# A change to a kernel

A Trainium2 kernel in raw Bass. Each change is traced through the code before it is run; then its result is given, and at the end why.

## The inputs

From the reference program:

~~~python
D_MODEL = 1024
BATCH = 1
SEQ = 512
DEPTH = 1
DEC_BATCH = 8
DEC_SEQ = 1
PAST_LEN = 4096
PAGE_SIZE = 128
D_A = D_MODEL
D_B = D_MODEL
D_C = D_MODEL
K_A = 3
K_B = 31
CHUNK = 128
C_GROUPS = 8
C_HEAD = D_C // C_GROUPS
N_BRANCH = 3
SPLIT_WIDTHS = (D_A, D_A, D_A, D_B, D_B, D_C, D_C, N_BRANCH * D_MODEL)
D_IN_TOTAL = 3 * D_A + 2 * D_B + 2 * D_C + N_BRANCH * D_MODEL
N_EXPERTS = 16
N_EXPERT_GROUPS = 4
EXPERTS_PER_GROUP = N_EXPERTS // N_EXPERT_GROUPS
TOP_K = 2
D_EXPERT = D_MODEL // 2
ALPHA = (2 * DEPTH) ** 0.25
BETA = (8 * DEPTH) ** -0.25
LN_EPS = 1e-5
kernel_name = 'parallel_conv_chunkmlp_moe_decode_step'
_drawn_inputs = setup_inputs
def setup_inputs(seed: int = 0) -> dict:
    key = jax.random.key(seed)
    ks = iter(jax.random.split(key, 40))
    f32 = jnp.float32
    def nrm(shape, scale):
        return jax.random.normal(next(ks), shape, f32) * scale
    return {
        'x_prompt': nrm((BATCH, SEQ, D_MODEL), 1.0),
        'x_sample': nrm((DEC_BATCH, DEC_SEQ, D_MODEL), 1.0),
        'state_conv_a': nrm((DEPTH, DEC_BATCH, K_A - 1, D_A), 1.0),
        'state_conv_b': nrm((DEPTH, DEC_BATCH, K_B - 1, D_B), 1.0),
        'w_in': nrm((DEPTH, D_MODEL, D_IN_TOTAL), D_MODEL ** -0.5),
        'conv_a_w': nrm((DEPTH, K_A, D_A), K_A ** -0.5),
        'w_a_out': nrm((DEPTH, D_A, D_MODEL), BETA * D_A ** -0.5),
        'conv_b_w': nrm((DEPTH, K_B, D_B), K_B ** -0.5),
        'conv_b_bias': nrm((DEPTH, D_B), 0.02),
        'norm_b_g': 1.0 + nrm((DEPTH, D_B), 0.1),
        'norm_b_b': nrm((DEPTH, D_B), 0.02),
        'w_b_out': nrm((DEPTH, D_B, D_MODEL), BETA * D_B ** -0.5),
        'v_norm_g': 1.0 + nrm((DEPTH, D_C), 0.1),
        'v_norm_b': nrm((DEPTH, D_C), 0.02),
        'w_spatial': nrm((DEPTH, C_GROUPS, CHUNK, CHUNK), CHUNK ** -0.5),
        'b_spatial': 1.0 + nrm((DEPTH, C_GROUPS, CHUNK), 0.1),
        'w_c_out': nrm((DEPTH, D_C, D_MODEL), BETA * D_C ** -0.5),
        'w_o': nrm((DEPTH, D_MODEL, D_MODEL), BETA * D_MODEL ** -0.5),
        'ln1_g': 1.0 + nrm((DEPTH, D_MODEL), 0.1),
        'ln1_b': nrm((DEPTH, D_MODEL), 0.02),
        'router_w': nrm((D_MODEL, N_EXPERTS), D_MODEL ** -0.5),
        'router_b': nrm((N_EXPERTS,), 0.01),
        'expert_w_gate': nrm((DEPTH, N_EXPERTS, D_MODEL, D_EXPERT), D_MODEL ** -0.5),
        'expert_w_up': nrm((DEPTH, N_EXPERTS, D_MODEL, D_EXPERT), D_MODEL ** -0.5),
        'expert_w_down': nrm((DEPTH, N_EXPERTS, D_EXPERT, D_MODEL), BETA * D_EXPERT ** -0.5),
        'ln2_g': 1.0 + nrm((DEPTH, D_MODEL), 0.1),
        'ln2_b': nrm((DEPTH, D_MODEL), 0.02),
    }
def setup_inputs(seed=0):
    import zlib
    import numpy as np
    out = dict(_drawn_inputs(seed))
    spreads = {}
    factors = {'norm_b_b': 8.0, 'v_norm_b': 2.778, 'ln2_b': 2.816, 'conv_b_bias': 3.829}
    for name, (base, spread) in spreads.items():
        noise = np.random.default_rng([zlib.crc32(name.encode()), seed]).standard_normal(out[name].shape)
        drawn = base * np.exp(spread * noise) if base else spread * noise
        out[name] = __import__('jax').numpy.asarray(drawn.astype(out[name].dtype))
    for name, factor in factors.items():
        out[name] = (out[name] * factor).astype(out[name].dtype)
    return out
~~~

## The kernel

This version passes the check below. Parts that the changes do not touch are left out, as marked.

~~~python
from contextlib import ExitStack
import concourse.bass as bass
from concourse import mybir
F32 = mybir.dt.float32
F32R = mybir.dt.float32r
BF16 = mybir.dt.bfloat16
I32 = mybir.dt.int32
ALU = mybir.AluOpType
ACT = mybir.ActivationFunctionType
AX = mybir.AxisListType
P = 128
D = 1024
KB = D // P
TP, TS = 512, 8
T = TP + TS
HALF = T // 2
NTB = 5
KA, KC = 3, 31
# ... lines 19 to 25 stand in the diff
R_CONVB, R_CONVA, R_BIAS, R_NBG, R_NBB, R_VG, R_VB, R_L1G, R_L1B, R_STA = 0, 31, 34, 35, 36, 37, 38, 39, 40, 41
NROWS = R_STA + 2 * TS
N_S1 = 0
N_GA = N_S1 + 6 * KB
# ... lines 30 to 33 left out
N_END = N_WO + KB
ROUNDS = [("rows", 1), ("xs", 0), ("sb0", 1), ("sb1", 0), ("ws0", 1), ("ws1", 0),
# ... lines 36 to 43 stand in the diff
class Tally:
    def __init__(self, eng, sem, start=0):
        self.eng, self.sem, self.base, self.n, self.var = eng, sem, start, 0, None
# ... lines 47 to 52 left out
    def wait(self, lag=0):
        self.eng.wait_ge(self.sem, self.value(lag))
# ... lines 55 to 59 left out
def rep(ap, axis, n):
    v = ap.unsqueeze(axis)
    shape = list(v.shape)
    shape[axis] = n
    return v.to_broadcast(shape)
def build(nc, x_prompt, x_sample, state_conv_a, state_conv_b, w_in, conv_a_w, w_a_out, conv_b_w, conv_b_bias,
          norm_b_g, norm_b_b, w_b_out, v_norm_g, v_norm_b, w_spatial, b_spatial, w_c_out, w_o, ln1_g, ln1_b,
# ... lines 67 to 73 stand in the diff
    c_out_v = w_c_out[0].rearrange("(k p) n -> p k n", p=P)
    o_v = w_o[0].rearrange("(k p) n -> p k n", p=P)
# ... lines 76 to 78 left out
    with ExitStack() as ctx:
        U = KB * T * 4
        base = (nc.sbuf_base + 31) // 32 * 32
# ... lines 82 to 89 left out
        def place(name, where, shape, dt=F32, plus=0):
            return nc.alloc_sbuf_tensor_at(name, shape, dt, offset=at[where] + plus)
        def sb(name, shape, dt=F32):
            size = 1
            for n in shape[1:]:
                size *= n
            region(name, size * (2 if dt == BF16 else 4))
            return place(name, name, shape, dt)
        def sem(name):
            return ctx.enter_context(nc.semaphore(name))
        p_hi, p_lo = place("p_hi", "P_HI", [P, KB, T], F32R), place("p_lo", "P_LO", [P, KB, T], F32R)
        q_hi, q_lo = place("q_hi", "Q_HI", [P, KB, T], F32R), place("q_lo", "Q_LO", [P, KB, T], F32R)
        x_hi, x_lo = place("x_hi", "X_HI", [P, KB, T], F32R), place("x_lo", "X_LO", [P, KB, T], F32R)
        cb = place("cb", "CB", [P, KB, T])
# ... lines 104 to 107 left out
        sq = place("sq", "Q_LO", [P, KB, T])
        sq_h = place("sq_h", "V", [P, KB, T])
# ... lines 110 to 118 left out
        sb_t = place("sb_t", "Q_LO", [P, KB, TS, KC - 1])
        w_gate = [place("w_gate0", "P_HI", [P, KB, EF]), place("w_gate1", "Q_HI", [P, KB, EF])]
# ... lines 121 to 140 stand in the diff
        w00 = sb("w00", [P, KB])
        ws_t = sb("ws_t", [P, KB, P])
        ident = sb("ident", [P, P])
        mean_w = sb("mean_w", [P, P])
        tail_b = sb("tail_b", [P, KB, 38])
        tail_a = sb("tail_a", [P, KB, 10])
        samp_b = sb("samp_b", [P, KB, TS])
# ... lines 148 to 153 stand in the diff
        tri = sb("tri", [P, P], BF16)
        ones_b = sb("ones_b", [P, P], BF16)
        id_cols = sb("id_cols", [P, NTB, 2], BF16)
        probs, oh1, oh2, t1, t2, posm = (place(f"router{i}", "b_pad", [P, NTB, E], plus=i * NTB * E * 4) for i in range(6))
        e_off, c4 = sb("e_off", [P, NTB, E]), sb("c4", [P, NTB, E])
        mb = sb("mb", [P, NTB, E], BF16)
# ... lines 160 to 168 stand in the diff
        pr = [ctx.enter_context(nc.psum_tensor(f"pr{i}", [P, 2, 512], F32)) for i in range(2)]
        work = [ctx.enter_context(nc.psum_tensor(f"work{i}", [P, 2, 512], F32)) for i in range(2)]
# ... lines 171 to 177 left out
        evacuated = sem("evacuated")
        gated = sem("gated")
# ... lines 180 to 186 stand in the diff
        v_ready = sem("v_ready")
        tails_ready = sem("tails_ready")
# ... lines 189 to 191 left out
        a_split, b_split, c_split, merged_split = sem("a_split"), sem("b_split"), sem("c_split"), sem("merged_split")
        conv_done = sem("conv_done")
        b_normed, b_sig = sem("b_normed"), sem("b_sig")
        spatial_read = sem("spatial_read")
        pos_read = sem("pos_read")
        h_pre = sem("h_pre")
        h_ready = sem("h_ready")
        h_tok_ready = sem("h_tok_ready")
        h_stored = sem("h_stored")
# ... lines 201 to 211 left out
        class Pass:
            def __init__(self, tag):
                self.onehot_ready, self.ids_mm, self.ids_ready = sem(tag + "onehot"), sem(tag + "ids_mm"), sem(tag + "ids_ready")
                self.gathered = [sem(tag + "gathered0"), sem(tag + "gathered1")]
                self.turned, self.hs_t_ready = sem(tag + "turned"), sem(tag + "hs_t")
# ... lines 217 to 220 left out
                self.silu_ready, self.u_ready, self.y_ready = sem(tag + "silu"), sem(tag + "u"), sem(tag + "y_ready")
                self.stored = [sem(tag + "stored0"), sem(tag + "stored1")]
        first, further = Pass("first_"), Pass("more_")
# ... lines 224 to 230 stand in the diff
        READ.update({f"ht{b}": (h_tok_ready, b + 1) for b in range(NTB)})
        def work_wait(eng, name):
            if BEFORE[name]:
                eng.wait_ge(*READ[BEFORE[name]])
# ... lines 235 to 238 left out
        def _(sp):
# ... lines 240 to 248 left out
            def pairs(n0, gate, out_v):
                with sp.Fori(0, KB) as o:
                    load(0, o * 2 + n0, in_v, o * P + gate)
                    load(1, o * 2 + (n0 + 1), out_v, o * P)
# ... lines 253 to 263 left out
            def expert_load(ps, s, e, which):
                dst, src, k, sems = {"gate": (w_gate, gate_v, KB, ps.gate_in), "up": (w_up, up_v, KB, ps.up_in),
                                     "down": (w_down, down_v, FB, ps.down_in)}[which]
                sp.dma_start(dst[s][:], src[:, bass.ds(e * k, k), :]).then_inc(sems[s], 16)
            def expert_pass(ps, row0, n0, ready):
                for s in range(2):
                    if s < len(ready):
                        ready[s]()
                    for which in ("gate", "up", "down"):
                        expert_load(ps, s, s, which)
                if ready:
# ... lines 275 to 281 stand in the diff
                        t = e + n0
                        for which, done in (("gate", ps.gate_done), ("up", ps.up_done), ("down", ps.down_done)):
                            sp.wait_ge(done, t + 1)
                            expert_load(ps, s, e + 2, which)
                        store(s, e, t)
                for s in range(2):
                    store(s, E - 2 + s, n0 + E - 2 + s)
# ... lines 289 to 293 left out
            def h_out():
                for b in range(NTB):
                    n = P if b < 4 else TS
                    sp.wait_ge(h_tok_ready, b + 1)
                    sp.dma_start(h_rows[b * P:b * P + n, :], h_tok[0:n, b, :]).then_inc(h_stored, 16)
            sp.sem_inc(first.stored[0], 16)
            sp.sem_inc(first.stored[1], 16)
            expert_pass(first, 0, 0, [slot0_free, slot1_free, h_out])
# ... lines 302 to 312 stand in the diff
            with sp.Else():
# ... lines 314 to 325 left out
        def _(pool):
# ... lines 327 to 337 left out
            def lower(slot, n):
                pool.wait_ge(w_rounded, n + 1)
                pool.tensor_tensor(w_lo[:, slot], raw[:, slot], w_hi[:, slot].bitcast(F32), ALU.subtract).then_inc(w_split, 1)
# ... lines 341 to 345 left out
            chain.wait()
            pool.affine_select(out=tri[:], in_=tri[:], compare_op=ALU.is_ge, fill=0.0, base=-1,
# ... lines 348 to 361 stand in the diff
                    t = e + n0
# ... lines 363 to 365 left out
                    pool.indirect_dma_start(out=hs[:, e % 2, :], out_offset=None, in_=h_rows,
                                            in_offset=bass.IndirectOffsetOnAxis(ap=ids[:, e:e + 1], axis=0)).then_inc(ps.gathered[e % 2], 16)
            pool.wait_ge(h_stored, 16 * NTB)
            gathers(first, 0)
            def finish(table):
                pool.wait_ge(y_read, 1)
                pool.wait_ge(slots_ready, 2)
                def fetch(b):
                    n = P if b < 4 else TS
                    for dst, slot in ((y_a, slot_a), (y_b, slot_b)):
                        pool.indirect_dma_start(out=dst[0:n, b % 2, :], out_offset=None, in_=table,
                                                in_offset=bass.IndirectOffsetOnAxis(ap=slot[0:n, b:b + 1], axis=0)).then_inc(y_in[b % 2], 16)
                fetch(0)
                fetch(1)
                for b in range(NTB):
                    n = P if b < 4 else TS
                    pool.wait_ge(normed, b + 1)
                    pool.tensor_tensor(fin[0:n, b % 2, :], fin[0:n, b % 2, :], ln2_rows[0:n, 0, :], ALU.mult).then_inc(fin_g, 1)
# ... lines 384 to 396 stand in the diff
            for view, r, k in ((conv_b_w[0], R_CONVB, KC), (conv_a_w[0], R_CONVA, KA), (conv_b_bias, R_BIAS, 1), (norm_b_g, R_NBG, 1),
                               (norm_b_b, R_NBB, 1), (v_norm_g, R_VG, 1), (v_norm_b, R_VB, 1), (ln1_g, R_L1G, 1), (ln1_b, R_L1B, 1),
# ... lines 399 to 436 left out
            def gate_pairs(n0, m0, count, with_b=False):
                with act.Fori(0, count // 2) as i:
                    for b in range(2):
                        mm = i * 2 + (m0 + b)
                        for s in range(2):
                            n = i * 4 + (n0 + 2 * b + s)
                            next_w(s, i * 2 + (n0 // 2 + b), n)
                            if s == 0:
                                act.wait_ge(gated, mm + 26)
                            evacuate(n, pr[s], halves(ev[2 * b + s][:]), ACT.Copy if s else ACT.Sigmoid)
                        if with_b:
                            act.wait_ge(b_normed, i * 2 + (b + 1))
                            act.activation(sig_b[:, bass.ds(i * 2 + b, 1), :], cb[:, bass.ds(i * 2 + b, 1), :], ACT.Sigmoid).then_inc(b_sig, 1)
# ... lines 450 to 463 left out
            def root(name, k):
                act.wait_ge(round_done, DONE[name])
                if k:
# ... lines 467 to 474 stand in the diff
                act.activation(vt[:, c, :].rearrange("p (h t) -> p h t", h=2), work[TILE[f"vt{c}"]][:], ACT.Copy).then_inc(vt_ready, 1)
            for i, (name, k) in enumerate((("tailB", 38), ("tailA", 10), ("tailV", 8))):
                act.wait_ge(round_done, DONE[name])
                act.activation(tails[0:k, i, :].rearrange("p (h t) -> p h t", h=2), work[TILE[name]][0:k], ACT.Copy).then_inc(tails_ready, 1)
# ... lines 479 to 484 left out
            singles(N_U, 8, 8)
# ... lines 486 to 492 stand in the diff
                n = P if b < 4 else TS
                act.wait_ge(round_done, DONE[f"ht{b}"])
                act.activation(h_tok[0:n, b, :].rearrange("p (h t) -> p h t", h=2), work[TILE[f"ht{b}"]][0:n], ACT.Copy).then_inc(h_tok_ready, 1)
            act.wait_ge(proj_done, 2 + N_END)
            act.dma_start(ln2_rows[:, 0, :], ln2_g[0].partition_broadcast(P)).then_inc(late_in, 16)
# ... lines 498 to 512 stand in the diff
                    for s in range(2):
                        expert(ps, s, i * 2 + s + n0, i + i0, True)
                for s in range(2):
                    expert(ps, s, n0 + (E - 2 + s), i0 + (E // 2 - 1), s == 0)
            act.sem_inc(first.hs_t_ready, 1)
            act.sem_inc(first.y_ready, 1)
# ... lines 519 to 525 stand in the diff
                    expert_pass(further, q * E, q * (E // 2))
# ... lines 527 to 540 left out
        def _(pe):
# ... lines 542 to 573 left out
            def project(slot, n, hi, lo):
                pe.wait_ge(w_split, n + 3)
                pe.wait_ge(evacuated, n + 1)
                for k in range(KB):
                    for w, x in ((w_hi, hi), (w_hi, lo), (w_lo, hi)):
                        for h in range(2):
                            mm = pe.matmul(pr[slot][:, h, 0:HALF], w[:, slot, k, :], x[:, k, h * HALF:(h + 1) * HALF],
                                           start=(k == 0 and w is w_hi and x is hi), stop=(k == KB - 1 and w is w_lo))
                mm.then_inc(proj_done, 1)
# ... lines 583 to 591 stand in the diff
                    project(r % 2, j * 6 + r, x_hi, x_lo)
            def pairs(n0, count, hi, lo, ready):
                with pe.Fori(0, count) as o:
                    project(0, o * 2 + n0, x_hi, x_lo)
                    pe.wait_ge(ready, KB)
                    project(1, o * 2 + (n0 + 1), hi, lo)
            def singles(n0, hi, lo):
# ... lines 599 to 615 stand in the diff
                for g in range(KB):
                    mm = pe.transpose(work[TILE[f"vt{c}"]][:, g // 4, g % 4 * P:(g % 4 + 1) * P], v[:, g, c * P:(c + 1) * P], ident[:])
                mm.then_inc(round_done, 1)
            for name, src in (("tailB", tail_b[:]), ("tailA", tail_a[:]), ("tailV", v[:, :, TP:T])):
                work_wait(pe, name)
# ... lines 621 to 625 left out
            for q in range(4):
                work_wait(pe, f"sp{q}")
                for i in range(2):
                    g = 2 * q + i
                    for c in range(4):
                        mm = pe.matmul(work[TILE[f"sp{q}"]][:, i, c * P:(c + 1) * P], vt[:, c, g * P:(g + 1) * P], ws_t[:, g, :],
                                       start=True, stop=True)
                mm.then_inc(round_done, 1)
            singles(N_U, x_hi, x_lo)
            pairs(N_GC, KB, q_hi, q_lo, c_split)
# ... lines 636 to 652 stand in the diff
                n = P if b < 4 else TS
                work_wait(pe, f"ht{b}")
                for k in range(KB):
                    mm = pe.transpose(work[TILE[f"ht{b}"]][0:n, k // 4, k % 4 * P:(k % 4 + 1) * P], m[:, k, b * P:b * P + n], ident[:])
                mm.then_inc(round_done, 1)
            pe.wait_ge(mb_ready, 1)
# ... lines 659 to 669 stand in the diff
                    pe.wait_ge(ps.y_ready, n0 + 1)
                    for s in range(2):
# ... lines 672 to 684 stand in the diff
                for h, (w, landed, done) in enumerate(((w_gate, ps.gate_in, ps.gate_done), (w_up, ps.up_in, ps.up_done))):
# ... lines 686 to 692 stand in the diff
                    turn(ps, 1 - s, t + 1, use + s)
                pe.wait_ge(ps.down_in[s], use * 16 + 16)
                pe.wait_ge(ps.u_ready, t + 1)
# ... lines 696 to 702 stand in the diff
                find_ids(ps, n0)
                turn(ps, 0, n0, i0)
                with pe.Fori(0, E // 2 - 1) as i:
                    for s in range(2):
                        expert(ps, s, i * 2 + s + n0, i + i0, True)
                for s in range(2):
                    expert(ps, s, n0 + (E - 2 + s), i0 + (E // 2 - 1), s == 0)
# ... lines 710 to 716 stand in the diff
                    expert_pass(further, q * E, q * (E // 2))
# ... lines 718 to 721 left out
        def _(dve):
            chain = Tally(dve, dve_chain)
            last = [chain]
            def do(ins, tally=chain):
                tally.inc(ins)
                last[0] = tally
            def settle():
                last[0].wait()
# ... lines 730 to 736 stand in the diff
            to_var, to_scale, to_fin = (Tally(dve, s) for s in (var_ready, scale_ready, fin_ready))
            def col(k, r):
                return par[:, bass.ds(k * NROWS + r, 1)]
            def blk(t, k, a=0, b=T):
                return t[:, bass.ds(k, 1), a:b].rearrange("p o t -> p (o t)")
# ... lines 742 to 771 left out
            def branches(j):
# ... lines 773 to 786 left out
                dve.wait_ge(evacuated, j * 6 + (5 + 3))
                settle()
                do(dve.tensor_tensor(acc_a[:], acc_a[:], ev[4][:], ALU.mult), gates)
                settle()
                do(dve.tensor_copy(blk(p_hi, j), acc_a[:]))
# ... lines 792 to 804 stand in the diff
            settle()
            looped = ((chain, 39), (gates, 3), (to(a_split), 1), (to(conv_done), 1))
# ... lines 807 to 812 left out
            def centre(name, z):
                dve.wait_ge(round_done, DONE[name])
                for h in range(2):
                    part = z[:, :, h * HALF:(h + 1) * HALF]
                    do(dve.tensor_tensor(part, part, rep(work[TILE[name]][:, h, 0:HALF], 1, KB), ALU.subtract),
# ... lines 818 to 824 stand in the diff
                do(dve.reciprocal(std[:], std[:]))
                settle()
                do(dve.tensor_tensor(z[:], z[:], rep(std[:], 1, KB), ALU.mult), to(std_used))
                settle()
            def affine(z, k, g, b, tally):
                do(dve.tensor_scalar(z[:, k, :], z[:, k, :], col(k, g), col(k, b), ALU.mult, ALU.add), tally)
            def merge(n0, o, b, how):
                dve.wait_ge(evacuated, o * 2 + (n0 + 1 + 3))
                gate, prod = ev[2 * b], ev[2 * b + 1]
                if how == "first":
                    do(dve.tensor_tensor(blk(m, o), gate[:], prod[:], ALU.mult), gates)
                    return
                do(dve.tensor_tensor(gate[:], gate[:], prod[:], ALU.mult))
                settle()
                do(dve.tensor_tensor(blk(m, o), blk(m, o), gate[:], ALU.add), gates)
                if how == "last":
                    settle()
                    split(blk(m, o), blk(q_hi, o), blk(q_lo, o), to(merged_split))
            def split(z, hi, lo, tally):
                do(dve.tensor_copy(hi, z))
# ... lines 845 to 862 stand in the diff
            for q in range(4):
                dve.wait_ge(round_done, DONE[f"sp{q}"])
# ... lines 865 to 902 left out
            for i in range(KB):
                dve.wait_ge(evacuated, N_WO + i + 3)
# ... lines 905 to 915 stand in the diff
            over_e = lambda t: rep(t[:], 2, E)
            def step(ins, tally=chain):
                do(ins, tally)
                settle()
# ... lines 920 to 927 stand in the diff
            step(dve.tensor_reduce(s_sum[:], probs[:], AX.X, ALU.add))
            step(dve.reciprocal(s_sum[:], s_sum[:]))
# ... lines 930 to 953 left out
            do(dve.tensor_tensor(s_w1[:], s_w1[:], s_sum[:], ALU.mult))
# ... lines 955 to 979 stand in the diff
            hot, cast, us = Tally(dve, first.onehot_ready), Tally(dve, first.ids_ready, 2), Tally(dve, first.u_ready)
            dve.sem_inc(first.ids_ready, 2)
# ... lines 982 to 984 left out
            for oh, out in ((oh1, slot_a), (oh2, slot_b)):
# ... lines 986 to 988 left out
                do(dve.tensor_reduce(s_slot[:], t2[:], AX.X, ALU.add))
# ... lines 990 to 1001 stand in the diff
                more = Tally(dve, more_posm)
# ... lines 1003 to 1009 stand in the diff
                        t.leave(PASSES - 1)
# ... lines 1011 to 1016 left out
            def combine(b):
# ... lines 1018 to 1026 stand in the diff
                step(dve.bn_aggr(agg[0:n, s, 0:2], stats[0:n, s].rearrange("p h c -> p (h c)")), to_var)
                dve.wait_ge(std2_ready, b + 1)
# ... lines 1029 to 1060 left out
~~~

## The check

Each version is built for the chip and then run in the instruction-level simulator with its race detector on. The run must end, and the outputs must be finite and agree with the reference within bounds. A version can fail by a data race, a semaphore race, a deadlock, NaN or inf, wrong values, a read of memory that it has not written, or a refusal by the build. The simulator fills memory that was never written with NaN and refuses most reads of bytes that still belong to an earlier tile. The race detector takes semaphore waits and drains, with what follows from them, as order. Queue order serves between TensorE's matmuls and transposes, except in the row-tile case below; on another engine it does not order a compute instruction's write after an earlier compute instruction's read, whatever the distance. It also counts as data races, when nothing orders them, two engines on one PSUM bank and 32-partition quadrant, reads included; two matmuls from different row tiles of one tiling mode into one bank and quadrant; and two Pool instructions in which different Q7 cores both read or both write the same 16 partitions, the cores being counted from each operand's start partition. A wait on an engine's compute instruction covers its earlier compute instructions. Most reads of SBUF or PSUM bytes last written under another tensor's name are refused, padding included.

## Change 1, to the kernel above

~~~diff
--- before.py
+++ after.py
@@ -19,7 +19,8 @@
 E, EF = 16, 512
 FB = EF // P
 GROUPS, PER_GROUP = 4, 4
-PASSES = 5
+C = 96
+PASSES = -(-T // C)
 ALPHA = 2.0 ** 0.25
 EPS = 1e-5
 A_BG, A_CG, A_H, B_VAL, B_GATE, C_U, C_V, G_A, G_B, G_C = (D * i for i in range(10))
@@ -36,8 +37,8 @@
           ("meanV", 0), ("varV", 0), ("meanB", 1), ("varB", 0),
           ("vt0", 1), ("vt1", 0), ("vt2", 1), ("vt3", 0), ("tailB", 1), ("tailA", 0), ("tailV", 1),
           ("sp0", 0), ("sp1", 1), ("sp2", 0), ("sp3", 1),
-          ("meanH", 0), ("varH", 0), ("logits", 1), ("ht0", 0), ("ht1", 1), ("ht2", 0), ("ht3", 1), ("ht4", 0),
-          ("pos", 1)]
+          ("meanH", 0), ("varH", 1), ("logits", 0), ("ht0", 1), ("ht1", 0), ("ht2", 1), ("ht3", 0), ("ht4", 1),
+          ("pos", 0)]
 DONE = {name: i + 1 for i, (name, _) in enumerate(ROUNDS)}
 TILE = dict(ROUNDS)
 BEFORE = {name: next((n for n, t in reversed(ROUNDS[:i]) if t == tile), None) for i, (name, tile) in enumerate(ROUNDS)}
@@ -67,7 +68,7 @@
           router_w, router_b, expert_w_gate, expert_w_up, expert_w_down, ln2_g, ln2_b,
           y_prompt, y_sample, new_a_prompt, new_b_prompt, new_a_sample, new_b_sample, new_v_sample):
     h_rows = nc.dram_tensor("h_rows", (T, D), F32, kind="Internal").ap()
-    y_rows = nc.dram_tensor("y_rows", (PASSES * E * P, D), F32, kind="Internal").ap()
+    y_rows = nc.dram_tensor("y_rows", (PASSES * E * C, D), F32, kind="Internal").ap()
     in_v = w_in[0].rearrange("(k p) n -> p k n", p=P)
     a_out_v = w_a_out[0].rearrange("(k p) n -> p k n", p=P)
     b_out_v = w_b_out[0].rearrange("(k p) n -> p k n", p=P)
@@ -121,20 +122,20 @@
         w_up = [place("w_up0", "P_HI", [P, KB, EF], plus=16384), place("w_up1", "Q_HI", [P, KB, EF], plus=16384)]
         w_down = [place("w_down0", "P_HI", [P, FB, D], plus=32768), place("w_down1", "Q_HI", [P, FB, D], plus=32768)]
         h_tok = place("h_tok", "X_LO", [P, NTB, D])
-        hs = place("hs", "X_LO", [P, 2, D], plus=NTB * D * 4)
-        hs_t = place("hs_t", "M", [P, 2, KB, P])
-        silu = place("silu", "M", [P, 2, FB, P], plus=2 * D * 4)
-        u_t = place("u_t", "M", [P, 2, FB, P], plus=3 * D * 4)
-        y_out = place("y_out", "RING", [P, 2, D])
+        hs = place("hs", "X_LO", [C, 2, D], plus=NTB * D * 4)
+        hs_t = place("hs_t", "M", [P, 2, KB, C])
+        silu = place("silu", "M", [P, 2, FB, C], plus=2 * D * 4)
+        u_t = place("u_t", "M", [P, 2, FB, C], plus=3 * D * 4)
+        y_out = place("y_out", "RING", [C, 2, D])
         ln2_rows = place("ln2_rows", "RING", [P, 2, D], plus=2 * D * 4)
-        onehot = place("onehot", "RING", [P, 2, NTB, P], BF16, plus=4 * D * 4)
+        onehot = place("onehot", "RING", [P, 2, NTB, C], BF16, plus=4 * D * 4)
         y_a = place("y_a", "P_HI", [P, 2, D])
         y_b = place("y_b", "P_HI", [P, 2, D], plus=2 * D * 4)
         fin = place("fin", "P_HI", [P, 2, D], plus=4 * D * 4)
         ev = [sb(f"ev{i}", [P, T]) for i in range(5)]
         b_pad = sb("b_pad", [P, KC - 1 + T])
         a_pad = sb("a_pad", [P, KA - 1 + T])
-        acc_b = sb("acc_b", [P, TP])
+        acc_b = sb("acc_b", [P, T])
         acc_a = sb("acc_a", [P, T])
         par = sb("par", [P, KB * NROWS])
         bs = sb("bs", [P, KB, P])
@@ -148,6 +149,8 @@
         samp_a = sb("samp_a", [P, KB, TS])
         samp_t = sb("samp_t", [P, KB, TS])
         std = sb("std", [P, T])
+        sums_b = acc_b
+        sums = acc_a
         eps_t = sb("eps_t", [P, 1])
         rw = sb("rw", [P, KB, E])
         rb = sb("rb", [P, E])
@@ -160,9 +163,9 @@
         g_m1, g_m2, g_t, g_best = (sb(f"g{i}", [P, NTB, GROUPS]) for i in range(4))
         s_max, s_sum, s_w1, s_w2, s_ps, s_t, s_slot = (sb(f"s{i}", [P, NTB]) for i in range(7))
         slot_a, slot_b = sb("slot_a", [P, NTB], I32), sb("slot_b", [P, NTB], I32)
-        ids = sb("ids", [P, E], I32)
+        ids = sb("ids", [C, E], I32)
         count_i = sb("count_i", [P, 1], I32)
-        iota = ev[0][:, 0:P]
+        iota = ev[0][:, 0:C]
         stats = sb("stats", [P, 2, 2, 6])
         agg = sb("agg", [P, 2, 4])
         assert cursor[0] <= nc.sbuf_usable_end - 64, (cursor[0], nc.sbuf_usable_end)
@@ -180,7 +183,8 @@
         round_done = sem("round_done")
         dve_chain = sem("dve_chain")
         setup_done = sem("setup_done")
-        sq_ready = sem("sq_ready")
+        summed = sem("summed")
+        h_centred, h_white, sq_h_ready = sem("h_centred"), sem("h_white"), sem("sq_h_ready")
         centred = sem("centred")
         std_ready = sem("std_ready")
         std_used = sem("std_used")
@@ -224,7 +228,7 @@
         block = ctx.enter_context(nc.Block())
         READ = {"rows": (setup_done, 1), "xs": (x_split, KB + 1), "sb0": (setup_done, 2), "sb1": (setup_done, 3),
                 "ws0": (setup_done, 4), "ws1": (setup_done, 5), "meanV": (centred, 1), "varV": (std_ready, 1),
-                "meanB": (centred, 2), "varB": (std_ready, 2), "meanH": (centred, 3), "varH": (std_ready, 3),
+                "meanB": (centred, 2), "varB": (std_ready, 2), "meanH": (h_centred, KB), "varH": (std_ready, 3),
                 "tailB": (tails_ready, 1), "tailA": (tails_ready, 2), "tailV": (tails_ready, 3), "logits": (logits_ready, 1)}
         READ.update({f"vt{c}": (vt_ready, c + 1) for c in range(4)})
         READ.update({f"sp{q}": (spatial_read, q + 1) for q in range(4)})
@@ -275,7 +279,7 @@
                     ready[2]()
                 def store(s, e, t):
                     sp.wait_ge(ps.y_ready, t + 2)
-                    sp.dma_start(y_rows[bass.ds(e * P + row0, P), :], y_out[:, s]).then_inc(ps.stored[s], 16)
+                    sp.dma_start(y_rows[bass.ds(e * C + row0, C), :], y_out[:, s]).then_inc(ps.stored[s], 16)
                 with sp.Fori(0, E // 2 - 1) as i:
                     for s in range(2):
                         e = i * 2 + s
@@ -302,11 +306,11 @@
             for s in range(2):
                 sp.wait_ge(first.stored[s], 16 * (E // 2 + 1))
             n_max = further_passes(sp)
-            with sp.If(n_max > P):
+            with sp.If(n_max > C):
                 sp.sem_inc(further.stored[0], 16)
                 sp.sem_inc(further.stored[1], 16)
                 with sp.Fori(0, PASSES - 1) as q:
-                    expert_pass(further, q * (E * P) + E * P, q * E, [])
+                    expert_pass(further, q * (E * C) + E * C, q * E, [])
                 for s in range(2):
                     sp.wait_ge(further.stored[s], 16 * (E // 2 * (PASSES - 1) + 1))
                 sp.nop()
@@ -348,14 +352,14 @@
                                pattern=[[1, P]], channel_multiplier=-1)
             pool.iota(id_cols[:, :, 0], pattern=[[P, NTB]], base=0, channel_multiplier=0, allow_small_or_imprecise_dtypes=True)
             pool.iota(id_cols[:, :, 1], pattern=[[0, NTB]], base=0, channel_multiplier=1, allow_small_or_imprecise_dtypes=True)
-            pool.iota(e_off[:], pattern=[[0, NTB], [P, E]], base=0, channel_multiplier=0, allow_small_or_imprecise_dtypes=True)
+            pool.iota(e_off[:], pattern=[[0, NTB], [C, E]], base=0, channel_multiplier=0, allow_small_or_imprecise_dtypes=True)
             pool.iota(c4[:].rearrange("p b (g i) -> p (b g) i", i=PER_GROUP), pattern=[[0, NTB * GROUPS], [-1, PER_GROUP]],
                       base=PER_GROUP, channel_multiplier=0, allow_small_or_imprecise_dtypes=True).then_inc(const_ready, 1)
             with pool.Fori(0, (N_END - N_GA) // 2) as j:
                 for s in range(2):
                     lower(s, j * 2 + (N_GA + s))
             pool.wait_ge(h_pre, KB)
-            pool.iota(iota, pattern=[[1, P]], base=0, channel_multiplier=0,
+            pool.iota(iota, pattern=[[1, C]], base=0, channel_multiplier=0,
                       allow_small_or_imprecise_dtypes=True).then_inc(const_ready, 1)
             def gathers(ps, n0):
                 for e in range(E):
@@ -384,13 +388,13 @@
                     if b + 2 < NTB:
                         fetch(b + 2)
             n_max = further_passes(pool)
-            with pool.If(n_max > P):
+            with pool.If(n_max > C):
                 pool.wait_ge(first.turned, 2 + E)
                 with pool.Fori(0, PASSES - 1) as q:
                     gathers(further, q * E)
                 finish(y_rows)
             with pool.Else():
-                finish(y_rows[0:E * P, :])
+                finish(y_rows[0:E * C, :])
         @block.scalar
         def _(act):
             act.sem_inc(evacuated, 2)
@@ -467,8 +471,9 @@
                     act.wait_ge(std_used, k)
                 act.activation(halves(std[:]), work[TILE[name]][:, :, 0:HALF], ACT.Sqrt, bias=eps_t[:]).then_inc(std_ready, 1)
             gate_pairs(N_GA, 0, 4)
+            gate_pairs(N_GA + 8, 4, 2)
             root("varV", 0)
-            gate_pairs(N_GA + 8, 4, 4)
+            gate_pairs(N_GA + 12, 6, 2)
             root("varB", 1)
             for c in range(4):
                 act.wait_ge(round_done, DONE[f"vt{c}"])
@@ -486,7 +491,14 @@
             gate_pairs(N_GC, 16, 8, with_b=True)
             gate_pairs(N_GB, 24, 8)
             singles(N_WO, 32, 8, last=True)
+            for k in range(KB):
+                act.wait_ge(h_centred, k + 1)
+                act.activation(sq_h[:, k, :], m[:, k, :], ACT.Square).then_inc(sq_h_ready, 1)
             root("varH", 2)
+            for k in range(KB):
+                act.wait_ge(h_white, k + 1)
+                act.activation(m[:, k, :], m[:, k, :], ACT.Identity, scale=par[:, k * NROWS + R_L1G:k * NROWS + R_L1G + 1],
+                               bias=par[:, k * NROWS + R_L1B:k * NROWS + R_L1B + 1]).then_inc(h_ready, 1)
             act.wait_ge(logits_ready, 1)
             act.activation(probs[:], probs[:], ACT.Exp).then_inc(exp_ready, 1)
             for b in range(NTB):
@@ -498,15 +510,15 @@
             act.dma_start(ln2_rows[:, 1, :], ln2_b[0].partition_broadcast(P)).then_inc(late_in, 16)
             def turn_in(ps, s, t):
                 act.wait_ge(ps.turned, t + 3)
-                act.activation(hs_t[:, s].rearrange("p (h k) t -> p h (k t)", h=2), work[0][:], ACT.Copy).then_inc(ps.hs_t_ready, 1)
+                act.activation(hs_t[:, s].rearrange("p (h k) t -> p h (k t)", h=2), work[0][:, :, 0:KB // 2 * C], ACT.Copy).then_inc(ps.hs_t_ready, 1)
             def expert(ps, s, t, i, ahead):
                 act.wait_ge(ps.gate_done, t + 1)
-                act.activation(silu[:, s], pr[s][:, 0, :].rearrange("p (f t) -> p f t", f=FB), ACT.Silu).then_inc(ps.silu_ready, 1)
+                act.activation(silu[:, s], pr[s][:, 0, 0:FB * C].rearrange("p (f t) -> p f t", f=FB), ACT.Silu).then_inc(ps.silu_ready, 1)
                 if ahead:
                     turn_in(ps, 1 - s, t + 1)
                 act.wait_ge(ps.down_done, t + 1)
                 act.wait_ge(ps.stored[s], i * 16 + 16)
-                act.activation(y_out[:, s].rearrange("p (h n) -> p h n", h=2), work[1][:], ACT.Copy).then_inc(ps.y_ready, 1)
+                act.activation(y_out[:, s].rearrange("p (h n) -> p h n", h=2), work[1][0:C], ACT.Copy).then_inc(ps.y_ready, 1)
             def expert_pass(ps, n0, i0):
                 turn_in(ps, 0, n0)
                 with act.Fori(0, E // 2 - 1) as i:
@@ -519,7 +531,7 @@
             act.wait_ge(mb_ready, 1)
             expert_pass(first, 0, 0)
             n_max = further_passes(act)
-            with act.If(n_max > P):
+            with act.If(n_max > C):
                 act.sem_inc(further.hs_t_ready, 1)
                 act.sem_inc(further.y_ready, 1)
                 with act.Fori(0, PASSES - 1) as q:
@@ -583,9 +595,7 @@
             def mean(name, z):
                 work_wait(pe, name)
                 for h in range(2):
-                    for k in range(KB):
-                        mm = pe.matmul(work[TILE[name]][:, h, 0:HALF], mean_w[:], z[:, k, h * HALF:(h + 1) * HALF],
-                                       start=(k == 0), stop=(k == KB - 1))
+                    mm = pe.matmul(work[TILE[name]][:, h, 0:HALF], mean_w[:], z[:, h * HALF:(h + 1) * HALF], start=True, stop=True)
                 mm.then_inc(round_done, 1)
             with pe.Fori(0, KB) as j:
                 for r in range(6):
@@ -599,17 +609,18 @@
                 with pe.Fori(0, KB // 2) as i:
                     for s in range(2):
                         project(s, i * 2 + (n0 + s), hi, lo)
+            pairs(N_GA, 3, p_hi, p_lo, a_split)
             pe.wait_ge(const_ready, 2)
-            pe.wait_ge(evacuated, N_GA + 2)
-            mean("meanV", v)
-            pairs(N_GA, 4, p_hi, p_lo, a_split)
-            pe.wait_ge(sq_ready, 1)
-            mean("varV", sq)
-            pe.wait_ge(conv_done, KB)
-            mean("meanB", cb)
-            pairs(N_GA + 8, 4, p_hi, p_lo, a_split)
-            pe.wait_ge(sq_ready, 2)
-            mean("varB", sq)
+            pe.wait_ge(summed, 1)
+            mean("meanV", sums)
+            pairs(N_GA + 6, 2, p_hi, p_lo, a_split)
+            pe.wait_ge(summed, 2)
+            mean("varV", sums)
+            pe.wait_ge(summed, 3)
+            mean("meanB", sums_b)
+            pairs(N_GA + 10, 3, p_hi, p_lo, a_split)
+            pe.wait_ge(summed, 4)
+            mean("varB", sums)
             pe.wait_ge(v_ready, KB)
             for c in range(4):
                 work_wait(pe, f"vt{c}")
@@ -636,17 +647,22 @@
             pairs(N_GB, KB, p_hi, p_lo, b_split)
             pe.wait_ge(merged_split, KB)
             singles(N_WO, q_hi, q_lo)
-            pe.wait_ge(h_pre, KB)
-            mean("meanH", m)
-            pe.wait_ge(sq_ready, 3)
-            mean("varH", sq_h)
+            pe.wait_ge(summed, 5)
+            mean("meanH", sums)
+            work_wait(pe, "varH")
+            for k in range(KB):
+                pe.wait_ge(sq_h_ready, k + 1)
+                for h in range(2):
+                    mm = pe.matmul(work[TILE["varH"]][:, h, 0:HALF], mean_w[:], sq_h[:, k, h * HALF:(h + 1) * HALF],
+                                   start=(k == 0), stop=(k == KB - 1))
+            mm.then_inc(round_done, 1)
             pe.wait_ge(late_in, 32)
             pe.wait_ge(h_ready, KB)
             work_wait(pe, "logits")
             for b in range(NTB):
                 n = P if b < 4 else TS
                 for k in range(KB):
-                    mm = pe.matmul(work[1][0:n, 0, b * E:(b + 1) * E], m[:, k, b * P:b * P + n], rw[:, k, :],
+                    mm = pe.matmul(work[0][0:n, 0, b * E:(b + 1) * E], m[:, k, b * P:b * P + n], rw[:, k, :],
                                    start=(k == 0), stop=(k == KB - 1))
             mm.then_inc(round_done, 1)
             for b in range(NTB):
@@ -659,11 +675,11 @@
             pe.wait_ge(const_ready, 3)
             work_wait(pe, "pos")
             for b in range(NTB):
-                mm = pe.matmul(work[1][:, 0, b * E:(b + 1) * E], tri[:], mb[:, b, :], start=True, stop=(b == 0))
+                mm = pe.matmul(work[0][:, 0, b * E:(b + 1) * E], tri[:], mb[:, b, :], start=True, stop=(b == 0))
                 for c in range(b):
-                    mm = pe.matmul(work[1][:, 0, b * E:(b + 1) * E], ones_b[:], mb[:, c, :], start=False, stop=(c == b - 1))
+                    mm = pe.matmul(work[0][:, 0, b * E:(b + 1) * E], ones_b[:], mb[:, c, :], start=False, stop=(c == b - 1))
             for b in range(NTB):
-                mm = pe.matmul(work[1][:, 0, NTB * E:(NTB + 1) * E], ones_b[:], mb[:, b, :], start=(b == 0), stop=(b == NTB - 1))
+                mm = pe.matmul(work[0][:, 0, NTB * E:(NTB + 1) * E], ones_b[:], mb[:, b, :], start=(b == 0), stop=(b == NTB - 1))
             mm.then_inc(round_done, 1)
             def find_ids(ps, n0):
                 with pe.Fori(0, E // 2) as i:
@@ -672,13 +688,13 @@
                         pe.wait_ge(ps.onehot_ready, i * 2 + s + n0 + 1)
                         pe.wait_ge(ps.ids_ready, i * 2 + s + n0 + 1)
                         for b in range(NTB):
-                            mm = pe.matmul(work[1][:, s, 0:2], onehot[:, s, b, :], id_cols[:, b, :], start=(b == 0), stop=(b == NTB - 1))
+                            mm = pe.matmul(work[1][0:C, s, 0:2], onehot[:, s, b, :], id_cols[:, b, :], start=(b == 0), stop=(b == NTB - 1))
                         mm.then_inc(ps.ids_mm, 1)
             def turn(ps, s, t, use):
                 pe.wait_ge(ps.gathered[s], use * 16 + 16)
                 pe.wait_ge(ps.hs_t_ready, t + 1)
                 for k in range(KB):
-                    mm = pe.transpose(work[0][:, k // 4, k % 4 * P:(k % 4 + 1) * P], hs[:, s, k * P:(k + 1) * P], ident[:])
+                    mm = pe.transpose(work[0][:, k // 4, k % 4 * C:(k % 4 + 1) * C], hs[:, s, k * P:(k + 1) * P], ident[0:C, 0:C])
                 mm.then_inc(ps.turned, 1)
             def expert(ps, s, t, use, ahead):
                 pe.wait_ge(ps.hs_t_ready, t + 2)
@@ -686,7 +702,7 @@
                     pe.wait_ge(landed[s], use * 16 + 16)
                     for f in range(FB):
                         for k in range(KB):
-                            mm = pe.matmul(pr[s][:, h, f * P:(f + 1) * P], w[s][:, k, f * P:(f + 1) * P], hs_t[:, s, k, :],
+                            mm = pe.matmul(pr[s][:, h, f * C:(f + 1) * C], w[s][:, k, f * P:(f + 1) * P], hs_t[:, s, k, :],
                                            start=(k == 0), stop=(k == KB - 1))
                     mm.then_inc(done, 1)
                 if ahead:
@@ -696,7 +712,7 @@
                 pe.wait_ge(ps.y_ready, t + 1)
                 for f in range(FB):
                     for h in range(2):
-                        mm = pe.matmul(work[1][:, h, :], u_t[:, s, f, :], w_down[s][:, f, h * 512:(h + 1) * 512],
+                        mm = pe.matmul(work[1][0:C, h, :], u_t[:, s, f, :], w_down[s][:, f, h * 512:(h + 1) * 512],
                                        start=(f == 0), stop=(f == FB - 1))
                 mm.then_inc(ps.down_done, 1)
             def expert_pass(ps, n0, i0):
@@ -710,7 +726,7 @@
             pe.sem_inc(first.turned, 2)
             expert_pass(first, 0, 0)
             n_max = further_passes(pe)
-            with pe.If(n_max > P):
+            with pe.If(n_max > C):
                 pe.sem_inc(further.turned, 2)
                 pe.wait_ge(first.y_ready, E + 1)
                 with pe.Fori(0, PASSES - 1) as q:
@@ -730,7 +746,7 @@
             gates = Tally(dve, gated, 3)
             dve.sem_inc(gated, 3)
             tallies = {s: Tally(dve, s) for s in (setup_done, x_split, tail_cols, a_split, b_split, c_split, merged_split, conv_done,
-                                                  b_normed, centred, sq_ready, std_used, v_ready, spatial_read, h_pre, h_ready)}
+                                                  b_normed, centred, summed, h_centred, h_white, std_used, v_ready, spatial_read, h_pre)}
             def to(s):
                 return tallies[s]
             to_logits, to_mb, to_count, to_slots = (Tally(dve, s) for s in (logits_ready, mb_ready, count_ready, slots_ready))
@@ -792,13 +808,13 @@
                 do(dve.tensor_scalar(blk(cb, j, 0, TP), b_pad[:, 0:TP], col(j, R_CONVB), col(j, R_BIAS), ALU.mult, ALU.add))
                 chain.wait(1)
                 do(dve.tensor_tensor(blk(p_lo, j), acc_a[:], blk(p_hi, j).bitcast(F32), ALU.subtract), to(a_split))
-                do(dve.tensor_scalar(acc_b[:], b_pad[:, 1:1 + TP], col(j, R_CONVB + 1), None, ALU.mult))
+                do(dve.tensor_scalar(acc_b[:, 0:TP], b_pad[:, 1:1 + TP], col(j, R_CONVB + 1), None, ALU.mult))
                 for k in range(2, KC):
-                    acc = acc_b[:] if k % 2 else blk(cb, j, 0, TP)
+                    acc = acc_b[:, 0:TP] if k % 2 else blk(cb, j, 0, TP)
                     chain.wait(1)
                     do(dve.scalar_tensor_tensor(acc, b_pad[:, k:k + TP], col(j, R_CONVB + k), acc, ALU.mult, ALU.add))
                 settle()
-                do(dve.tensor_tensor(blk(cb, j, 0, TP), blk(cb, j, 0, TP), acc_b[:], ALU.add))
+                do(dve.tensor_tensor(blk(cb, j, 0, TP), blk(cb, j, 0, TP), acc_b[:, 0:TP], ALU.add))
                 do(dve.scalar_tensor_tensor(blk(cb, j, TP, T), b_pad[:, KC - 1 + TP:], col(j, R_CONVB + KC - 1), blk(samp_b, j, 0, TS),
                                             ALU.mult, ALU.add), to(conv_done))
                 settle()
@@ -818,7 +834,10 @@
                        to(centred) if h else chain)
             def squares(z, out):
                 settle()
-                do(dve.tensor_tensor(out[:], z[:], z[:], ALU.mult), to(sq_ready))
+                do(dve.tensor_tensor(out[:], z[:], z[:], ALU.mult))
+            def sum_blocks(z, out):
+                settle()
+                do(dve.tensor_reduce(out[:], z[:].rearrange("p k t -> p t k"), AX.X, ALU.add), to(summed))
             def whiten(z, k):
                 dve.wait_ge(std_ready, k)
                 settle()
@@ -845,18 +864,23 @@
                 settle()
                 do(dve.tensor_tensor(lo, z, hi.bitcast(F32), ALU.subtract), tally)
             merge(N_GA, 0, 0, "first")
+            sum_blocks(v, sums)
+            merge(N_GA, 1, 1, "first")
+            merge(N_GA, 2, 0, "first")
             centre("meanV", v)
-            merge(N_GA, 1, 1, "first")
             squares(v, sq)
-            merge(N_GA, 2, 0, "first")
             merge(N_GA, 3, 1, "first")
+            sum_blocks(sq, sums)
+            sum_blocks(cb, sums_b)
+            merge(N_GA, 4, 0, "first")
+            centre("meanB", cb)
+            squares(cb, sq)
+            merge(N_GA, 5, 1, "first")
+            dve.wait_ge(std_ready, 1)
+            sum_blocks(sq, sums)
             whiten(v, 1)
             for k in range(KB):
                 affine(v, k, R_VG, R_VB, to(v_ready))
-            merge(N_GA, 4, 0, "first")
-            centre("meanB", cb)
-            merge(N_GA, 5, 1, "first")
-            squares(cb, sq)
             merge(N_GA, 6, 0, "first")
             merge(N_GA, 7, 1, "first")
             whiten(cb, 2)
@@ -905,11 +929,18 @@
                 do(dve.scalar_tensor_tensor(m[:, i, :], x_hi[:, i, :].bitcast(F32), ALPHA, ev[2 * (i % 2)][:], ALU.mult, ALU.add), gates)
                 settle()
                 do(dve.scalar_tensor_tensor(m[:, i, :], x_lo[:, i, :].bitcast(F32), ALPHA, m[:, i, :], ALU.mult, ALU.add), to(h_pre))
-            centre("meanH", m)
-            squares(m, sq_h)
-            whiten(m, 3)
+                if i:
+                    to(h_pre).wait()
+                    do(dve.tensor_tensor(sums[:], m[:, 0, :] if i == 1 else sums[:], m[:, i, :], ALU.add), chain if i < KB - 1 else to(summed))
+            dve.wait_ge(round_done, DONE["meanH"])
             for k in range(KB):
-                affine(m, k, R_L1G, R_L1B, to(h_ready))
+                mk = m[:, k, :].rearrange("p (h t) -> p h t", h=2)
+                do(dve.tensor_tensor(mk, mk, work[TILE["meanH"]][:, :, 0:HALF], ALU.subtract), to(h_centred))
+            dve.wait_ge(std_ready, 3)
+            do(dve.reciprocal(std[:], std[:]))
+            settle()
+            for k in range(KB):
+                do(dve.tensor_tensor(m[:, k, :], m[:, k, :], std[:], ALU.mult), to(h_white))
             grp = lambda t: t[:].rearrange("p b (g i) -> p (b g) i", i=PER_GROUP)
             flat = lambda t: t[:].rearrange("p b g -> p (b g)")
             over4 = lambda t: rep(flat(t), 2, PER_GROUP)
@@ -920,8 +951,8 @@
             step(dve.memset(probs[:], 0.0))
             dve.wait_ge(late_in, 32)
             dve.wait_ge(round_done, DONE["logits"])
-            do(dve.tensor_tensor(probs[:, 0:4, :], work[1][:, 0, 0:4 * E].rearrange("p (b e) -> p b e", e=E), rep(rb[:], 1, 4), ALU.add))
-            step(dve.tensor_tensor(probs[0:TS, 4, :], work[1][0:TS, 0, 4 * E:5 * E], rb[0:TS, :], ALU.add))
+            do(dve.tensor_tensor(probs[:, 0:4, :], work[0][:, 0, 0:4 * E].rearrange("p (b e) -> p b e", e=E), rep(rb[:], 1, 4), ALU.add))
+            step(dve.tensor_tensor(probs[0:TS, 4, :], work[0][0:TS, 0, 4 * E:5 * E], rb[0:TS, :], ALU.add))
             step(dve.tensor_reduce(s_max[:], probs[:], AX.X, ALU.max))
             step(dve.tensor_tensor(probs[:], probs[:], over_e(s_max), ALU.subtract), to_logits)
             dve.wait_ge(exp_ready, 1)
@@ -955,25 +986,25 @@
             step(dve.tensor_tensor(s_w2[:], s_w2[:], s_sum[:], ALU.mult))
             pos = t1
             dve.wait_ge(round_done, DONE["pos"])
-            do(dve.tensor_copy(pos[:], work[1][:, 0, 0:NTB * E].rearrange("p (b e) -> p b e", e=E)))
-            step(dve.tensor_reduce(s_ps[:, 0:1], work[1][:, 0, NTB * E:(NTB + 1) * E], AX.X, ALU.max))
+            do(dve.tensor_copy(pos[:], work[0][:, 0, 0:NTB * E].rearrange("p (b e) -> p b e", e=E)))
+            step(dve.tensor_reduce(s_ps[:, 0:1], work[0][:, 0, NTB * E:(NTB + 1) * E], AX.X, ALU.max))
             do(dve.tensor_copy(count_i[:], s_ps[:, 0:1]), to_count)
             step(dve.tensor_tensor(posm[:], pos[:], mb[:], ALU.mult))
             step(dve.scalar_tensor_tensor(posm[:], mb[:], -1.0, posm[:], ALU.add, ALU.add))
             def find_ids(ps, n0, hot, cast):
                 for e in range(0, E, 2):
                     for s in range(2):
-                        do(dve.tensor_tensor(onehot[:, s], rep(iota, 1, NTB), rep(posm[:, :, e + s], 2, P), ALU.is_equal), hot)
+                        do(dve.tensor_tensor(onehot[:, s], rep(iota, 1, NTB), rep(posm[:, :, e + s], 2, C), ALU.is_equal), hot)
                     for s in range(2):
                         dve.wait_ge(ps.ids_mm, n0 + (e + s + 1))
                         with nc.allow_low_precision(reason="whole numbers"):
-                            do(dve.tensor_reduce(ids[:, e + s:e + s + 1], work[1][:, s, 0:2], AX.X, ALU.add), cast)
+                            do(dve.tensor_reduce(ids[:, e + s:e + s + 1], work[1][0:C, s, 0:2], AX.X, ALU.add), cast)
             def experts(ps, n0, tally):
                 def one(s, t):
                     dve.wait_ge(ps.silu_ready, t + 1)
                     dve.wait_ge(ps.up_done, t + 1)
                     do(dve.tensor_tensor(u_t[:, s].rearrange("p f t -> p (f t)"), silu[:, s].rearrange("p f t -> p (f t)"),
-                                         pr[s][:, 1, :], ALU.mult), tally)
+                                         pr[s][:, 1, 0:FB * C], ALU.mult), tally)
                 with dve.Fori(0, E // 2) as i:
                     for s in range(2):
                         one(s, i * 2 + s + n0)
@@ -990,12 +1021,16 @@
                 step(dve.tensor_reduce(s_ps[:], probs[:], AX.X, ALU.add))
                 step(dve.tensor_tensor(s_slot[:], s_slot[:], s_ps[:], ALU.add))
                 for k in range(1, PASSES):
-                    step(dve.tensor_scalar(s_t[:], s_ps[:], float(k * P), float(E * P - P), ALU.is_ge, ALU.mult))
+                    step(dve.tensor_scalar(s_t[:], s_ps[:], float(k * C), float(E * C - C), ALU.is_ge, ALU.mult))
                     step(dve.tensor_tensor(s_slot[:], s_slot[:], s_t[:], ALU.add))
                 step(dve.tensor_copy(out[:], s_slot[:]), to_slots)
+            dve.wait_ge(h_stored, 16 * NTB)
+            for b in range(NTB):
+                n = P if b < 4 else TS
+                do(dve.tensor_scalar(h_tok[0:n, b, :], h_tok[0:n, b, :], ALPHA, None, ALU.mult))
             experts(first, 0, us)
             n_max = further_passes(dve)
-            with dve.If(n_max > P):
+            with dve.If(n_max > C):
                 dve.sem_inc(further.ids_ready, 2)
                 dve.wait_ge(first.y_ready, E + 1)
                 hot, cast, us = Tally(dve, further.onehot_ready), Tally(dve, further.ids_ready, 2), Tally(dve, further.u_ready)
@@ -1003,7 +1038,7 @@
                 with dve.Fori(0, PASSES - 1) as q:
                     for t, n in ((hot, E), (cast, E), (more, 1)):
                         t.enter(q, n)
-                    do(dve.tensor_scalar(posm[:], posm[:], -float(P), None, ALU.add), more)
+                    do(dve.tensor_scalar(posm[:], posm[:], -float(C), None, ALU.add), more)
                     settle()
                     find_ids(further, q * E, hot, cast)
                     for t in (hot, cast, more):
@@ -1018,9 +1053,8 @@
                 n, s = P if b < 4 else TS, b % 2
                 dve.wait_ge(y_in[s], 32 * (b // 2) + 32)
                 a = y_a[0:n, s, :]
-                step(dve.tensor_scalar(a, a, s_w1[0:n, b:b + 1], None, ALU.mult))
+                step(dve.scalar_tensor_tensor(a, a, s_w1[0:n, b:b + 1], h_tok[0:n, b, :], ALU.mult, ALU.add))
                 step(dve.scalar_tensor_tensor(a, y_b[0:n, s, :], s_w2[0:n, b:b + 1], a, ALU.mult, ALU.add))
-                step(dve.scalar_tensor_tensor(a, h_tok[0:n, b, :], ALPHA, a, ALU.mult, ALU.add))
                 for h in range(2):
                     do(dve.bn_stats(stats[0:n, s, h, :], y_a[0:n, s, h * 512:(h + 1) * 512]))
                 settle()
~~~

### Trace

1. Hunks in order.
- `C = 96`, `PASSES = -(-T // C)` = 6.
- `ROUNDS`: varH, ht0, ht2, ht4 move to tile 1; logits, ht1, ht3, pos to tile 0.
- `y_rows` has 6*16*96 rows. `hs`, `hs_t`, `silu`, `u_t`, `y_out`, `onehot`, `ids`, `iota` shrink to C. `acc_b` grows by 32 bytes.
- `sums` = `acc_a`, `sums_b` = `acc_b`.
- Semaphores `summed`, `h_centred`, `h_white`, `sq_h_ready` replace `sq_ready`; `READ["meanH"]` becomes `(h_centred, KB)`.
- Store rows, `If` bounds, iotas and table slice use C.
- ACT: varV root moves; it squares m and applies the LN1 affine.
- PE: means are one matmul per half over summed blocks; gate pairs split 3/2/3.
- DVE: block sums, running h sum, reordered norms, C in the router, `h_tok` scaled by ALPHA beforehand.

2. Does the new gate order cycle? PE projects mm 0..2, then waits `summed` 1. DVE `merge(N_GA, 0...)` waits evacuated N_GA+4, then sums v. ACT's mm=2 waits gated 28, which is 3+24+1, given by merge 0; mm=3 needs 29, merge 1. So meanV runs. PE then projects mm 3, 4 and waits `summed` 2; DVE passes centre, squares, merge 3 and the sum of sq. `summed` 3 is cb's sum, and meanB follows. PE projects mm 5..7; evacuation of mm 5 (gated 31, merge 3) precedes `root("varV")`, whose round is done. mm 6 needs merge 4, mm 7 merge 5. DVE's merge 5 needs only mm 5, then std_ready 1, and `summed` 4 follows. Every wait has an earlier source, and the PE order meanV, varV, meanB, varB matches `DONE`.

3. Who orders `sums`? Its first write comes after merge 0 and a settle, behind all convolution uses of acc_a. v is complete, since evacuated N_GA+4 covers ACT's earlier evacuations. The second write is behind round_done meanV in `centre`. The third is behind `dve.wait_ge(std_ready, 1)`, which follows varV's matmuls. The h sum is behind `whiten(cb, 2)`, hence std_ready 2. `sums_b` is written once. `squares(cb, sq)` rewrites sq after the sum that read it, behind later settles. Work tile 0 is reused for varV after centred 1 and for varB after std_ready 1. The deleted `conv_done` wait is replaced by `summed` 3 from DVE itself.

4. Running h sum: at i=1 it adds m0 and m1 after `to(h_pre).wait()`. At i=2 the settle after the gates instruction covers the i=1 write. At i=7 the add takes `to(summed)`, giving 5. Five counts, five PE waits.

5. Does ACT's part of LN1 collide on m? The DVE subtracts follow round_done meanH, which follows `summed` 5, so earlier DVE reads of m are ordered. ACT's square k waits h_centred k+1. sq_h lies in V; old DVE readers are covered by h_centred, and old PE readers by the meanH round behind it. PE varH waits sq_h_ready per k, and its tile-1 predecessor is sp3 (spatial_read 4). std is overwritten after std_used 2. DVE multiplies after std_ready 3, which covers ACT's squares. The settle after `reciprocal` orders both std and the earlier subtracts. ACT's affine waits h_white k+1, and h_ready counts 8 from ACT alone. The two pointers are [P,1] slices of `par` at the same columns as `col`; the Trainium skill allows per-partition scale and bias on ScalarE.

6. PSUM tiles after that. logits on work[0] waits h_centred 8, the last reader of meanH. ht0 on work[1] waits std_ready 3, the varH reader. ht1 waits logits_ready, ht2 h_tok_ready 1, ht3 h_tok_ready 2, ht4 h_tok_ready 3, pos h_tok_ready 4. All hard-coded `work[0]` uses for logits and pos agree with `TILE`.

7. ht4 now sits in work[1], and `find_ids` writes `work[1][0:C, s, 0:2]`, same bank and quadrant. Does anything order ACT's ht4 copy before that? pos only waits h_tok_ready 4. `onehot_ready` comes from DVE; exp_ready precedes the ht copies. There remains `pe.wait_ge(ps.y_ready, n0 + 1)`, met for n0 = 0 by `act.sem_inc(first.y_ready, 1)`, which stands after the ht loop on ACT. The PSUM page of the Trainium skill warns that a sequencer-only increment can fire before engine work completes. The check, however, states that a wait on an engine's compute instruction covers its earlier compute instructions, and this increment is later on ACT's stream. Lines 982 to 984 on DVE are left out. Under the stated rule it closes, though narrowly: it depends on how a bare increment counts.

8. `turn` on work[0] follows DVE's pos reads: the gather needs ids, cast after pos was read and settled. It also follows ht3's copy through h_stored.

9. Shapes at C. Transpose input is [96,128] with `ident[0:C, 0:C]`, output [128,96] at (k%4)*96, 384 columns per bank. The copy `work[0][:, :, 0:KB // 2 * C]` is [128,2,384], equal to hs_t regrouped. Gate and up fill 4*96 = 384 columns; Silu and the up multiply read 0:384. Down writes [0:96], copied to a 96-partition y_out. ids, gather and one-hot (96 stationary columns, K = 128) agree. Unmatched ids give row 0.

10. Slots: e*96 + pos, plus 16*96-96 for each k with pos ≥ 96k. For pos 100 in expert 3: 288+100+1440 = 1828, and the stored row is 1536+288+4 = 1828. Pass five starts at 5*1536, inside y_rows. posm falls by 96 per further pass, and all the engines' visible bounds use `n_max > C`. This branch may run where 128 did not suffice to enter it; it has its own set of semaphores, `further`, whose counts scale with PASSES.

11. `h_tok` scaling waits h_stored 80, all five stores, so neither an ACT write nor a DMA read is open. SP issues those stores after h_tok_ready without needing DVE's experts, so no cycle. It runs once, and `combine` uses the scaled rows: w1*a + ALPHA*h, then w2*b. The algebra is unchanged.

12. Space grows by 32 bytes for acc_b; semaphores by three. The new operands are legal: the strided reduce reads SBUF, and each subtract has one PSUM input.

13. The forecast is a pass. The riskiest access is find_ids writing work[1] over ht4, closed by the y_ready wait on ACT's later increment. If that bare increment does not count as completion, a PSUM race would be met there first.

Verdict before the run: it passes the check (chance of passing: 69 in 100).

### Result

The version failed with a data race.

~~~text
PsumBankConflict: PSUM bank conflict (core 0): PE WRITE(work1) and the earlier Activation READ(work1) both use PSUM bank 6, partitions 0-31, and nothing orders them: the earlier instruction is Activation instruction #294 and engine PE is only synchronized with Activation instructions through #293.
Prior Instruction I-1582 : ACT Activation wait:S[round_done]>=29 out=[dt.float32@h_tok_78_set+4096:[[5120, 8], [1, 1024]]] in=[dt.float32@work1_set:[[1024, 8], [1, 1024]], 0, 1, 0] func=ActivationFunctionType.Copy  update:S[h_tok_ready]++1
Current Instruction I-3273 :  PE Matmult wait:S[first_ids_ready]>=R[PE_tmp_3269] out=[dt.float32@work1_set:[[1024, 96], [1, 2]]] in=[dt.bfloat16@id_cols_115_set:[[10, 128], [1, 2]], dt.bfloat16@onehot_85_set:[[960, 128], [1, 96]]] start_tensor_calc=True stop_tensor_calc=False tile_size=(128, 128) tile_position=(0, 0) 
~~~

## Trying a fix

Step 7 names the fault: Activation #294, I-1582, reads eight partitions of work1 for ht4; PE's I-3273 writes bank 6 there, synchronized only through #293. The bare first.y_ready increment proves no completion. A repair needs PE to wait for the copy's own h_tok_ready count, five.

~~~diff
--- before.py
+++ after.py
@@ -724,4 +724,5 @@
                 for s in range(2):
                     expert(ps, s, n0 + (E - 2 + s), i0 + (E // 2 - 1), s == 0)
+            pe.wait_ge(h_tok_ready, NTB)
             pe.sem_inc(first.turned, 2)
             expert_pass(first, 0, 0)
~~~

The fifth h_tok_ready increment is attached to the ht4 copy, so PE reaches find_ids only after that read has completed. PE has already issued the ht4 transposes, and ACT needs nothing from the first expert pass before copying, so no cycle arises. No count or space changes. Later passes wait on y_ready counts from real copies. The remaining risk is a second fault in the routing or expert code that this message hid. Chance of passing: 87 in 100.

The patched version passed the check.

The run confirms the order that the patch adds, and that the check finds no second fault behind it; it was not run on a chip. The patch cures the fault. It gives up no part of the change: PE's next work in `expert_pass` is `find_ids`, which must not write before that read anyway. In the further passes `pe.wait_ge(first.y_ready, E + 1)` already covers the earlier copies, so no other place needs mending. The try's "A repair needs PE to wait for the copy's own h_tok_ready count" is too strict: a wait on an increment attached to a later ACT engine instruction, or a drain on ACT before the bare increment, would order the read as well.

## Why change 1 failed

By the Trainium skill's PSUM page, a sequencer-only increment shows dispatch, not completion. Before the change ht4 lay in `work[0]`; its next writer, `turn`, followed the gathers and `h_stored` `16 * NTB`.

On a chip an overlap would be a `PSUM_COLLISION` by that page, but several DVE operations lie between pos and the first one-hot matmul, so an overlap is unlikely; not run.

The trace in hindsight. Step 7 found the right pair and the right gap, "pos only waits h_tok_ready 4", then closed it wrongly: "Under the stated rule it closes, though narrowly". It took `act.sem_inc(first.y_ready, 1)` for an engine instruction to which "a wait on an engine's compute instruction covers its earlier compute instructions" applies, although the page cited in the same step warned against that. The code shows the contrast: `.then_inc(h_tok_ready, 1)` is attached to the copy, the `sem_inc` to nothing. Step 13 repeated the closure, though it named this race as the fallback.

The tile waits listed in step 6 recount correctly. The trace named no second fault, and the patched version passed with none.

To carry over. When rounds change PSUM tiles, find for the last reader of each tile the next writer outside the round table, and check that the writer waits for an increment attached to that read, to a later engine instruction on the same engine or to work that depends on the read, or for one that follows a drain or a wait covering the read. A bare `sem_inc` that only its place in the queue puts after the read is not such an order.
